# A change to a kernel

A Trainium2 kernel in Tile for eight cores. Each change is traced through the code before it is run; then its result is given, and at the end why.

## The inputs

From the reference program:

~~~python
D_MODEL = 1024
BATCH = 1
SEQ = 512
DEPTH = 2
N_MEM = 256
N_MIXERS = 2
N_GLA = (DEPTH + 1) // 2
N_CONV = DEPTH // 2
GLA_HEADS = 4
GLA_DK = 128
GLA_DV = 256
GLA_QK = GLA_HEADS * GLA_DK
GLA_V = GLA_HEADS * GLA_DV
GLA_GATE_RANK = 16
GLA_GATE_NORM = 16.0
GLA_CHUNK = 64
CONV_CH = D_MODEL
CONV_WIDTH = 31
MEM_HEADS = 4
MEM_DH = 128
MEM_W = MEM_HEADS * MEM_DH
D_FF = 2816
ALPHA = (2 * DEPTH) ** 0.25
BETA = (8 * DEPTH) ** -0.25
LN_EPS = 1e-5
RMS_EPS = 1e-6
GLA_IN = 2 * GLA_QK + 2 * GLA_V + GLA_GATE_RANK + MEM_W
GLA_OUT_IN = GLA_V + MEM_W
CONV_IN = 2 * CONV_CH + MEM_W
CONV_OUT_IN = CONV_CH + MEM_W
kernel_name = "hybrid_gla_conformer_deepnorm_memory"
_drawn_inputs = setup_float32
def setup_float32(seed: int = 0) -> dict:
    key = jax.random.key(0)
    ks = jax.random.split(key, 20)
    nrm = lambda k, shape, s: jax.random.normal(k, shape, jnp.float32) * s
    return {
        "x": nrm(ks[0], (BATCH, SEQ, D_MODEL), 1.0),
        "mem": nrm(ks[1], (BATCH, N_MEM, D_MODEL), 1.0),
        "ln_g": 1.0 + nrm(ks[2], (DEPTH, 3, D_MODEL), 0.01),
        "ln_b": nrm(ks[3], (DEPTH, 3, D_MODEL), 0.01),
        "ffn1_w_gu": nrm(ks[4], (DEPTH, D_MODEL, 2 * D_FF), D_MODEL ** -0.5),
        "ffn1_w_down": nrm(ks[5], (DEPTH, D_FF, D_MODEL), BETA * D_FF ** -0.5),
        "ffn2_w_gu": nrm(ks[6], (DEPTH, D_MODEL, 2 * D_FF), D_MODEL ** -0.5),
        "ffn2_w_down": nrm(ks[7], (DEPTH, D_FF, D_MODEL), BETA * D_FF ** -0.5),
        "mem_w_kv": nrm(ks[8], (DEPTH, D_MODEL, 2 * MEM_W), D_MODEL ** -0.5),
        "gla_w_in": nrm(ks[9], (N_GLA, D_MODEL, GLA_IN), D_MODEL ** -0.5),
        "gla_w_gate2": nrm(ks[10], (N_GLA, GLA_GATE_RANK, GLA_QK), GLA_GATE_RANK ** -0.5),
        "gla_b_gate": nrm(ks[11], (N_GLA, GLA_QK), 0.01),
        "gla_g_onorm": 1.0 + nrm(ks[12], (N_GLA, GLA_DV), 0.01),
        "gla_w_out": nrm(ks[13], (N_GLA, GLA_OUT_IN, D_MODEL), BETA * GLA_OUT_IN ** -0.5),
        "conv_w_in": nrm(ks[14], (N_CONV, D_MODEL, CONV_IN), D_MODEL ** -0.5),
        "conv_w_dw": nrm(ks[15], (N_CONV, CONV_WIDTH, CONV_CH), CONV_WIDTH ** -0.5),
        "conv_b_dw": nrm(ks[16], (N_CONV, CONV_CH), 0.01),
        "conv_ln_g": 1.0 + nrm(ks[17], (N_CONV, CONV_CH), 0.01),
        "conv_ln_b": nrm(ks[18], (N_CONV, CONV_CH), 0.01),
        "conv_w_out": nrm(ks[19], (N_CONV, CONV_OUT_IN, D_MODEL), BETA * CONV_OUT_IN ** -0.5),
    }
def setup_float32(seed=0):
    import zlib
    import numpy as np
    out = dict(_drawn_inputs(seed))
    spreads = {}
    factors = {'gla_w_gate2': 3.108,
     'gla_b_gate': 24.252,
     'gla_g_onorm': 55.629,
     'conv_b_dw': 8.0,
     'conv_ln_g': 53.668,
     'conv_ln_b': 54.165,
     'mem': 3.328,
     'mem_w_kv': 3.24}
    for name, (base, spread) in spreads.items():
        noise = np.random.default_rng([zlib.crc32(name.encode()), seed]).standard_normal(out[name].shape)
        drawn = base * np.exp(spread * noise) if base else spread * noise
        out[name] = __import__('jax').numpy.asarray(drawn.astype(out[name].dtype))
    for name, factor in factors.items():
        out[name] = (out[name] * factor).astype(out[name].dtype)
    return out
def setup_inputs():
    return {k: jnp.asarray(v).astype(jnp.bfloat16) for k, v in setup_float32(0).items()}
~~~

## The kernel

This version passes the check below. Parts that the changes do not touch are left out, as marked.

~~~python
from concourse import mybir
import concourse.bass as bass
BF = mybir.dt.bfloat16
F32 = mybir.dt.float32
I32 = mybir.dt.int32
ALU = mybir.AluOpType
ACT = mybir.ActivationFunctionType
GROUPS = [list(range(8))]
D = 1024
KC = 8
NH = 2
T = 256
J = 32
FF = 352
FW = (128, 128, 96)
ALPHA = 4.0 ** 0.25
# ... lines 17 to 22 stand in the diff
def input_shard_spec():
    return {
# ... lines 25 to 33 left out
class Kernel:
    def __init__(self, tc, ins, outs):
        self.tc, self.nc, self.ins, self.outs = tc, tc.nc, ins, outs
    def bank(self, name, dtype=F32, tag="mm"):
        n = 512 if dtype == F32 else 1024
        return (self.psA if tag == "mm" else self.psB).tile([128, n], dtype, name=name, tag=tag)
# ... lines 40 to 46 left out
        self.kv = xt.tile([128, 8, 2, 256], BF, name="kv")
        outs = [t for p in self.xr_bufs for t in p] + self.yr_bufs + self.gdst + self.cdst + [self.kv]
        self.ctx = self.tc.collective(replica_groups=GROUPS, shared_outs=[t[:] for t in outs], sems=N_SEMS)
        self.cc = self.ctx.__enter__()
# ... lines 51 to 54 left out
    def send(self, dst, src, **pattern):
        recv = self.cc.sems[self.sent]
        inc = self.cc.remote_dma_broadcast_einops(dst, src, remote_sem=recv, **pattern)
        self.cc.wait_inc(recv, inc, acquire=[dst])
        if self.sent == 0:
            self.ctx.__exit__(None, None, None)
        self.sent += 1
    def allgather(self, dst, src):
# ... lines 63 to 76 stand in the diff
        dn = self.wff.tile([128, 3, D], BF, name=f"{name}dn{l}", tag="dn")
        src = ins[f"{name}_w_gu"][l].rearrange("(c p) (two f) -> p c two f", p=128, two=2)
        cols = self.pid * FF
# ... lines 80 to 96 stand in the diff
        w = self.wmix.tile([128, 4, KC, 128], BF, name="gla_in")
        self.load_cols(w[:, 0], src, (pid >> 1) * 128, 128)
        self.load_cols(w[:, 1], src, (pid >> 1) * 128 + 512, 128)
        self.load_cols(w[:, 2], src, pid * 128 + 1024, 128)
        self.load_cols(w[:, 3], src, pid * 128 + 2048, 128)
        self.gla_in = w
    def load_qm(self, l):
        nc, ins = self.nc, self.ins
# ... lines 105 to 118 stand in the diff
        w = self.setup.tile([128, 2, KC, 128], BF, name="conv_in", tag="m_in")
# ... lines 120 to 146 stand in the diff
        nc.scalar.activation(out=m2[:], in_=mean, func=ACT.Square)
        v = self.small.tile([128, J], F32, name=f"{name}_v", tag="v")
        nc.vector.scalar_tensor_tensor(out=v[:], in0=e2, scalar=LN_EPS, in1=m2[:],
                                       op0=ALU.add, op1=ALU.subtract)
# ... lines 151 to 160 stand in the diff
        nc.vector.tensor_tensor(out=out, in0=t3[:], in1=b.unsqueeze(2).to_broadcast([128, KC, J]),
                                op=ALU.add)
    def residual_norm(self, h, ps, l, i):
# ... lines 164 to 169 left out
        zz = self.ztmp.tile([128, KC, 2, J], BF, name=f"{name}_zz", tag="zz")
# ... lines 171 to 179 left out
        self.xo[h] = xb[:]
# ... lines 181 to 186 left out
    def ffn(self, h, weights, l, i, chunk_outer=False):
        nc = self.nc
        gu, dn = weights
        name = f"f{l}{i}{h}"
        xr = self.xr[h]
        hid = self.hpool.tile([128, 3, T], BF, name=f"{name}_h", tag="hid")
        pss = [[None, None] for _ in range(3)]
        def bank(j, ab):
            if chunk_outer:
                pss[j][ab] = self.bank(f"{name}_gu{j}{ab}")[:, 0:T]
            elif ab == 0:
                p = self.bank(f"{name}_gu{j}")
# ... lines 199 to 215 stand in the diff
                    bank(j, ab)
            for c in range(KC):
# ... lines 218 to 226 stand in the diff
                for ab in range(2):
# ... lines 228 to 262 stand in the diff
        wkv = self.wmix.tile([128, 2, KC, 128], BF, name="wkv")
        for l in range(2):
            self.load(out=wkv[:, l], in_=ins["mem_w_kv"][l].rearrange("(c p) n -> p c n", p=128))
        m_in = self.setup.tile([128, 2, D], BF, name="m_in", tag="m_in")
        self.load(out=m_in[:], in_=ins["mem"][0].rearrange("(a p) d -> p a d", p=128))
        self.wkv, self.m_in = wkv, m_in
    def mem_kv(self):
        nc = self.nc
        wkv, m_in = self.wkv, self.m_in
        mt = self.setup.tile([128, KC, 256], BF, name="mt", tag="mt")
# ... lines 273 to 285 stand in the diff
        self.allgather(kv[:].rearrange("p r l m -> p r (l m)"), own[:].rearrange("p l m -> p (l m)"))
        yield
        self.v = []
        for l in range(2):
            v = self.wmix.tile([128, 2, 4, 128], BF, name=f"v{l}")
            pt = self.bank(f"v_ps{l}", BF)
# ... lines 292 to 298 stand in the diff
    def mem_attention(self, h, wqm, l, cat):
        nc = self.nc
        name = f"ma{l}{h}"
        xo = self.xo[h]
# ... lines 303 to 316 stand in the diff
        nc.vector.tensor_reduce(out=mx[:], in_=sc[:, 0:256], axis=mybir.AxisListType.X, op=ALU.max)
        nb = self.at.tile([128, 1], F32, name=f"{name}_nb", tag="manb")
        nc.vector.tensor_scalar(out=nb[:], in0=mx[:], scalar1=-scale, scalar2=None, op0=ALU.mult)
# ... lines 320 to 322 left out
        rs = self.at.tile([128, 1], F32, name=f"{name}_rs", tag="mars")
        nc.vector.reciprocal(out=rs[:], in_=sm[:])
        pn = self.at.tile([128, 256], BF, name=f"{name}_pn", tag="mapn")
        nc.vector.tensor_scalar(out=pn[:], in0=p[:], scalar1=rs[:], scalar2=None, op0=ALU.mult)
# ... lines 327 to 342 stand in the diff
        src = ins["gla_w_in"][0].rearrange("(c p) n -> p c n", p=128)
        wa = self.setup.tile([128, KC, 16], BF, name="wa", tag="wa")
        self.load(out=wa[:], in_=src[:, :, 3072:3088])
        w2 = self.setup.tile([16, 128], BF, name="w2", tag="w2")
# ... lines 347 to 353 stand in the diff
        for s in range(2):
# ... lines 355 to 361 stand in the diff
        mask = self.const.tile([128, 128], BF, name="att_mask")
        nc.gpsimd.memset(mask[:], 1.0)
# ... lines 364 to 367 left out
        keep = self.const.tile([128, T], BF, name="scan_keep")
        nc.gpsimd.memset(keep[:], 1.0)
# ... lines 370 to 377 stand in the diff
        xr = self.xr[h]
        name = f"gla{h}"
        g = self.gtmp
# ... lines 381 to 387 stand in the diff
        nc.scalar.activation(out=ab[:], in_=ps_g[:, 0:T], func=ACT.Abs, bias=self.b_gate)
        em = g.tile([128, T], F32, name=f"{name}_em", tag="g2")
        nc.scalar.activation(out=em[:], in_=ab[:], func=ACT.Exp, scale=-1.0)
        ln = g.tile([128, T], F32, name=f"{name}_ln", tag="g0")
# ... lines 392 to 409 left out
        qe = g.tile([128, T], BF, name=f"{name}_qe", tag="gqe")
        nc.vector.scalar_tensor_tensor(out=qe[:], in0=ps_qk[:, 0:T], scalar=128 ** -0.5, in1=e1[:],
                                       op0=ALU.mult, op1=ALU.mult)
        ke = g.tile([128, T], BF, name=f"{name}_ke", tag="gke")
        nc.vector.tensor_tensor(out=ke[:], in0=ps_qk[:, T:2 * T], in1=e2[:], op=ALU.mult)
        kd = g.tile([128, T], BF, name=f"{name}_kd", tag="gkd")
        last = e1[:].rearrange("p (n t) -> p n t", t=64)[:, :, 63:64]
        nc.vector.tensor_tensor(out=kd[:].rearrange("p (n t) -> p n t", t=64),
                                in0=ke[:].rearrange("p (n t) -> p n t", t=64),
                                in1=last.to_broadcast([128, T // 64, 64]), op=ALU.mult)
        yield
# ... lines 421 to 427 stand in the diff
        ps_r = self.bank(f"{name}_r")
        project(ps_r[:, 0:T], lambda c: w[:, 3, c])
        th = g.tile([128, T], F32, name=f"{name}_th", tag="g5")
        nc.scalar.activation(out=th[:], in_=ps_r[:, 0:T], func=ACT.Tanh, scale=0.5)
        tg = g.tile([128, T], F32, name=f"{name}_tg", tag="g6")
        nc.vector.tensor_scalar(out=tg[:], in0=th[:], scalar1=1.0, scalar2=self.g_half, op0=ALU.add, op1=ALU.mult)
        nc.vector.tensor_tensor(out=src[:, :, 1], in0=tg[:].rearrange("p (s j) -> p s j", j=J),
                                in1=ps_r[:, 0:T].rearrange("p (s j) -> p s j", j=J), op=ALU.mult)
# ... lines 436 to 483 stand in the diff
        self.got[h] = dst
        yield
    def gla_owner(self, h, cat, wout, l):
        nc = self.nc
        name = f"glo{h}"
        g = self.gtmp
        got = self.got[h]
        o, gs = got[:, :, 0], got[:, :, 1]
        sq = g.tile([128, 8, J], BF, name=f"{name}_sq", tag="osq")
        nc.scalar.activation(out=sq[:], in_=o, func=ACT.Square)
# ... lines 494 to 505 stand in the diff
                                    in1=rb, op=ALU.mult)
        yield
        yield from self.out_proj(h, cat, wout, l)
# ... lines 509 to 524 stand in the diff
    def conv_mix(self, h):
        nc = self.nc
        xr = self.xr[h]
        name = f"cv{h}"
        w = self.conv_in
# ... lines 530 to 536 stand in the diff
                nc.scalar.activation(out=th[:], in_=ps[:, T:2 * T], func=ACT.Tanh, scale=0.5)
                yield
        u0 = 30 + h * T
        nc.vector.scalar_tensor_tensor(out=self.ubuf[:, u0:u0 + T], in0=th[:], scalar=1.0, in1=ps[:, 0:T],
                                       op0=ALU.add, op1=ALU.mult)
        yield
# ... lines 543 to 549 stand in the diff
        src = self.ex.tile([128, 8, J], BF, name=f"{name}_src", tag="csrc")
        nc.scalar.activation(out=src[:], in_=po[:, 0:T].rearrange("p (s j) -> p s j", j=J), func=ACT.Identity,
                             bias=self.b_dw)
        self.alltoall(dst[:], src[:])
        self.got[h] = dst
        yield
    def conv_owner(self, h, cat, wout, l):
        nc = self.nc
        name = f"co{h}"
        got = self.got[h]
        zz = self.ztmp.tile([128, KC, 2, J], BF, name=f"{name}_zz", tag="zz")
        nc.scalar.activation(out=zz[:, :, 1], in_=got[:], func=ACT.Square)
        nc.vector.tensor_copy(zz[:, :, 0], got[:])
        n2 = self.ztmp.tile([128, KC, J], F32, name=f"{name}_n", tag="z")
        self.layer_norm(got[:], zz, self.cg_half, self.cb_half, n2[:], name)
        th = self.ztmp.tile([128, KC, J], F32, name=f"{name}_th", tag="t2")
        nc.scalar.activation(out=th[:], in_=n2[:], func=ACT.Tanh)
        nc.vector.scalar_tensor_tensor(out=cat[:, 0:8], in0=th[:], scalar=1.0, in1=n2[:], op0=ALU.add, op1=ALU.mult)
        yield
        yield from self.out_proj(h, cat, wout, l)
    def out_proj(self, h, cat, wout, l):
        nc = self.nc
# ... lines 572 to 595 stand in the diff
            nc.vector.tensor_copy(dst[:, 0:2], src[:, 0:2])
            nc.scalar.copy(out=dst[:, 2:4], in_=src[:, 2:4])
        self.xr[h] = xr
        xo = self.xpool.tile([128, KC, J], BF, name=f"xo0_{h}", tag=f"xb{h}")
        nc.vector.tensor_copy(xo[:].unsqueeze(1), xr[:, bass.ds(self.pid_v, 1)])
        self.xo[h] = xo[:]
    def constants(self):
        nc = self.nc
        from concourse.masks import make_identity
        self.ident = self.const.tile([128, 128], BF, name="ident")
        make_identity(nc, self.ident[:])
        self.quarter = self.const.tile([128, 128], BF, name="quarter")
        nc.vector.tensor_scalar(out=self.quarter[:], in0=self.ident[:], scalar1=0.25, scalar2=None, op0=ALU.mult)
        self.mean_w = self.const.tile([128, 128], BF, name="mean_w")
        nc.vector.memset(self.mean_w[:], 1.0 / D)
        self.rms_w = self.const.tile([128, 128], BF, name="rms_w")
        nc.vector.memset(self.rms_w[:], 1.0 / 256)
    def load_vectors(self):
# ... lines 614 to 631 stand in the diff
        nc.vector.tensor_scalar(out=half[:], in0=vec[:, 96:116], scalar1=0.5, scalar2=None, op0=ALU.mult)
        neg = self.const.tile([128, 1], F32, name="vec_neg")
        nc.vector.tensor_scalar(out=neg[:], in0=vec[:, 112:113], scalar1=-1.0, scalar2=None, op0=ALU.mult)
# ... lines 635 to 637 left out
    def store(self, h):
        nc = self.nc
        out = self.outs[0][0]
# ... lines 641 to 647 stand in the diff
        every = self.next_xr(h)[:].rearrange("p r c j -> p r (c j)")
# ... lines 649 to 653 left out
    def run(self):
# ... lines 655 to 657 left out
        with ExitStack() as st:
            pool = lambda n, b: st.enter_context(tc.sbuf_pool(name=n, bufs=b))
# ... lines 660 to 673 stand in the diff
            self.emit()
    def emit(self):
        nc = self.nc
# ... lines 677 to 752 stand in the diff
    Kernel(tc, ins, outs).run()
~~~

## The check

Each version is built for the chip and then run in the instruction-level simulator with its race detector on. The run must end, and the outputs must be finite and agree with the reference within bounds. A version can fail by a data race, a semaphore race, a deadlock, NaN or inf, wrong values, a read of memory that it has not written, or a refusal by the build. The simulator fills memory that was never written with NaN and refuses most reads of bytes that still belong to an earlier tile. Tile gives a tile its slot at its first write; tiles of one tag take their slots in the order in which the code first writes them, while other ready work may be reordered; a deadlock over slots is found when the kernel is built.

## Change 1, to the kernel above

~~~diff
--- before.py
+++ after.py
@@ -17,6 +17,7 @@
 LN_EPS = 1e-5
 RMS_EPS = 1e-6
 RSQRT_MAGIC = float(0x5F3759DF)
+RS_C, RS_A, RS_B = 0.37557039339563963, -3.334235360461588, 4.9968522774814685
 ALL = ("core_a", "core_b", "hbm")
 IN_FLIGHT = 4
 N_SEMS = 25
@@ -63,14 +64,26 @@
         self.send(dst, src, repeat="R p f -> S p R f")
     def alltoall(self, dst, src):
         self.send(dst, src, rearrange="R p S f -> S p R f")
+    def matmul(self, *args, **kw):
+        self.last_mm = self.nc.tensor.matmul(*args, **kw)
+    def transpose(self, *args):
+        self.last_mm = self.nc.tensor.transpose(*args)
     def load(self, out, in_):
         d = self.nc.sync.dma_start(out=out, in_=in_)
         if len(self.loads) >= IN_FLIGHT:
-            self.tc.add_manual_dep(
-                d.ins, self.loads[-IN_FLIGHT].ins.name,
-                mybir.DependencyInfo(mybir.DependencyClass.Sync, mybir.DependencyReason.DATA), reason="load pacing")
+            self.after(d, self.loads[-IN_FLIGHT])
         self.loads.append(d)
         return d
+    def after(self, later, earlier):
+        self.tc.add_manual_dep(
+            later.ins, earlier.ins.name,
+            mybir.DependencyInfo(mybir.DependencyClass.Sync, mybir.DependencyReason.DATA), reason="load pacing")
+    def later(self, out, in_):
+        self.waiting.append((out, in_))
+    def pump(self, n=1):
+        for _ in range(min(n, len(self.waiting))):
+            out, in_ = self.waiting.pop(0)
+            self.after(self.nc.sync.dma_start(out=out, in_=in_), self.last_mm)
     def load_ffn(self, name, l, by_chunk=False):
         nc, ins = self.nc, self.ins
         gu = self.wff.tile([128, KC, 2, FF], BF, name=f"{name}gu{l}", tag="gu")
@@ -80,17 +93,20 @@
         if by_chunk:
             for c in range(KC):
                 self.load(out=gu[:, c], in_=src[:, c, :, bass.ds(cols, FF)])
+                if c == 3:
+                    self.load_x(1)
         else:
-            for s in range(2):
-                for ab in range(2):
-                    self.load(out=gu[:, 4 * s:4 * s + 4, ab],
-                                      in_=src[:, 4 * s:4 * s + 4, ab, bass.ds(cols, FF)])
+            for ab in range(2):
+                for s in range(2):
+                    self.later(out=gu[:, 4 * s:4 * s + 4, ab],
+                               in_=src[:, 4 * s:4 * s + 4, ab, bass.ds(cols, FF)])
         wd = ins[f"{name}_w_down"][l]
         for k in range(3):
-            self.load(out=dn[0:FW[k], k], in_=wd[k * 128:k * 128 + FW[k]])
+            (self.load if by_chunk else self.later)(out=dn[0:FW[k], k], in_=wd[k * 128:k * 128 + FW[k]])
         return gu, dn
     def load_cols(self, tile_ap, src, col, width):
-        self.load(out=tile_ap, in_=src[:, :, bass.ds(col, width)])
+        for s in range(2):
+            self.later(out=tile_ap[:, 4 * s:4 * s + 4], in_=src[:, 4 * s:4 * s + 4, bass.ds(col, width)])
     def load_gla(self):
         nc, ins, pid = self.nc, self.ins, self.pid
         src = ins["gla_w_in"][0].rearrange("(c p) n -> p c n", p=128)
@@ -105,14 +121,14 @@
         src = ins["gla_w_in" if l == 0 else "conv_w_in"][0].rearrange("(c p) n -> p c n", p=128)
         c0 = 3088 if l == 0 else 2048
         w = (self.wmix if l == 0 else self.setup).tile([128, KC, 512], BF, name=f"wqm{l}", tag="wqm0" if l == 0 else "x_in")
-        for s in range(2):
-            self.load(out=w[:, 4 * s:4 * s + 4], in_=src[:, 4 * s:4 * s + 4, c0:c0 + 512])
+        for s in range(4):
+            self.later(out=w[:, 2 * s:2 * s + 2], in_=src[:, 2 * s:2 * s + 2, c0:c0 + 512])
         return w
     def load_out(self, l):
         src = self.ins["gla_w_out" if l == 0 else "conv_w_out"][0].rearrange("(k p) d -> p k d", p=128)
         w = self.wout.tile([128, 12, D], BF, name=f"wout{l}", tag="wout")
-        for k in (8, 10, 0, 2, 4, 6):
-            self.load(out=w[:, k:k + 2], in_=src[:, k:k + 2])
+        for k in (8, 9, 10, 11, 0, 1, 2, 3, 4, 5, 6, 7):
+            self.later(out=w[:, k], in_=src[:, k])
         return w
     def load_conv(self):
         src = self.ins["conv_w_in"][0].rearrange("(c p) n -> p c n", p=128)
@@ -120,27 +136,22 @@
         self.load_cols(w[:, 0], src, self.pid * 128, 128)
         self.load_cols(w[:, 1], src, self.pid * 128 + 1024, 128)
         self.conv_in = w
-    def rsqrt_newton(self, v, n, name):
-        nc = self.nc
-        y = self.small.tile([128, n], F32, name=f"{name}_y0", tag=f"rs_y{n}")
+    def rsqrt(self, v, n, name):
+        nc = self.nc
+        t = lambda k: self.small.tile([128, n], F32, name=f"{name}_{k}", tag=f"rs_{k}{n}")
+        y, q, w, p, r = t("y"), t("q"), t("w"), t("p"), t("r")
         nc.vector.tensor_scalar(out=y[:].bitcast(I32), in0=v.bitcast(I32), scalar1=-0.5,
                                 scalar2=RSQRT_MAGIC, op0=ALU.mult, op1=ALU.add)
-        for _ in range(2):
-            q = self.small.tile([128, n], F32, name=f"{name}_q", tag=f"rs_q{n}")
-            nc.vector.tensor_tensor(out=q[:], in0=y[:], in1=y[:], op=ALU.mult)
-            u = self.small.tile([128, n], F32, name=f"{name}_u", tag=f"rs_u{n}")
-            nc.vector.scalar_tensor_tensor(out=u[:], in0=q[:], scalar=-0.5, in1=v,
-                                           op0=ALU.mult, op1=ALU.mult)
-            y2 = self.small.tile([128, n], F32, name=f"{name}_y", tag=f"rs_y{n}")
-            nc.vector.scalar_tensor_tensor(out=y2[:], in0=u[:], scalar=1.5, in1=y[:],
-                                           op0=ALU.add, op1=ALU.mult)
-            y = y2
-        return y
+        nc.vector.tensor_tensor(out=q[:], in0=y[:], in1=y[:], op=ALU.mult)
+        nc.vector.tensor_tensor(out=w[:], in0=q[:], in1=v, op=ALU.mult)
+        nc.vector.scalar_tensor_tensor(out=p[:], in0=w[:], scalar=RS_A, in1=w[:], op0=ALU.add, op1=ALU.mult)
+        nc.vector.scalar_tensor_tensor(out=r[:], in0=p[:], scalar=RS_B, in1=y[:], op0=ALU.add, op1=ALU.mult)
+        return r
     def layer_norm(self, z, zz, g, b, out, name):
         nc = self.nc
         st = self.bank(f"{name}_st", tag="ln")
         for c in range(KC):
-            nc.tensor.matmul(st[:, 0:2 * J], lhsT=self.mean_w[:], rhs=zz[:, c],
+            self.matmul(st[:, 0:2 * J], lhsT=self.mean_w[:], rhs=zz[:, c],
                              start=c == 0, stop=c == KC - 1)
         mean, e2 = st[:, 0:J], st[:, J:2 * J]
         m2 = self.small.tile([128, J], F32, name=f"{name}_m2", tag="m2")
@@ -151,10 +162,10 @@
         t1 = self.ztmp.tile([128, KC, J], F32, name=f"{name}_t1", tag="t1")
         nc.vector.tensor_tensor(out=t1[:], in0=z, in1=mean.unsqueeze(1).to_broadcast([128, KC, J]),
                                 op=ALU.subtract)
-        rstd = self.rsqrt_newton(v[:], J, name)
+        rstd = self.rsqrt(v[:], J, name)
         t2 = self.ztmp.tile([128, KC, J], F32, name=f"{name}_t2", tag="t2")
-        nc.vector.tensor_tensor(out=t2[:], in0=t1[:], in1=g.unsqueeze(2).to_broadcast([128, KC, J]),
-                                op=ALU.mult)
+        nc.vector.scalar_tensor_tensor(out=t2[:], in0=t1[:], scalar=RS_C,
+                                       in1=g.unsqueeze(2).to_broadcast([128, KC, J]), op0=ALU.mult, op1=ALU.mult)
         t3 = self.ztmp.tile([128, KC, J], F32, name=f"{name}_t3", tag="t1")
         nc.vector.tensor_tensor(out=t3[:], in0=t2[:],
                                 in1=rstd[:].unsqueeze(1).to_broadcast([128, KC, J]), op=ALU.mult)
@@ -199,17 +210,20 @@
                 pss[j] = [p[:, 0:T], p[:, T:2 * T]]
         def mm(j, ab, c):
             w = FW[j]
-            nc.tensor.matmul(pss[j][ab][0:w], lhsT=gu[:, c, ab, j * 128:j * 128 + w], rhs=xr[:, :, c, :],
+            self.matmul(pss[j][ab][0:w], lhsT=gu[:, c, ab, j * 128:j * 128 + w], rhs=xr[:, :, c, :],
                              start=c == 0, stop=c == KC - 1)
-        def act(j):
+        us = [None] * 3
+        def gate(j):
             w = FW[j]
-            a, b = pss[j][0][0:w], pss[j][1][0:w]
-            th = self.hpool.tile([128, T], F32, name=f"{name}_th", tag="th")
+            a = pss[j][0][0:w]
+            th = self.hpool.tile([128, T], F32, name=f"{name}_th{j}", tag="th")
             nc.scalar.activation(out=th[0:w], in_=a, func=ACT.Tanh, scale=0.5)
-            u = self.hpool.tile([128, T], F32, name=f"{name}_u", tag="u")
-            nc.vector.scalar_tensor_tensor(out=u[0:w], in0=th[0:w], scalar=1.0, in1=a,
+            us[j] = self.hpool.tile([128, T], F32, name=f"{name}_u{j}", tag="u")
+            nc.vector.scalar_tensor_tensor(out=us[j][0:w], in0=th[0:w], scalar=1.0, in1=a,
                                            op0=ALU.add, op1=ALU.mult)
-            nc.vector.tensor_tensor(out=hid[0:w, j], in0=u[0:w], in1=b, op=ALU.mult)
+        def up(j):
+            w = FW[j]
+            nc.vector.tensor_tensor(out=hid[0:w, j], in0=us[j][0:w], in1=pss[j][1][0:w], op=ALU.mult)
         if chunk_outer:
             for j in range(3):
                 for ab in range(2):
@@ -218,9 +232,12 @@
                 for j in range(3):
                     for ab in range(2):
                         mm(j, ab, c)
+                if c in (3, 5):
+                    yield
             for j in range(3):
-                act(j)
-            for _ in range(6):
+                gate(j)
+                up(j)
+            for _ in range(4):
                 yield
         else:
             for j in range(3):
@@ -228,35 +245,49 @@
                     bank(j, ab)
                     for c in range(KC):
                         mm(j, ab, c)
-                    if ab == 1:
-                        act(j)
+                    (up if ab else gate)(j)
                     yield
         ysrc = self.ex.tile([128, 8, KC, J], BF, name=f"{name}_ys", tag="ysrc")
         yr = self.yr_bufs[h]
-        for c2 in range(4):
-            ps = self.bank(f"{name}_y{c2}")
+        banks = [None] * 4
+        def down(c2, ks):
+            if ks[0] == 0:
+                banks[c2] = self.bank(f"{name}_y{c2}")
+            for k in ks:
+                for cc in range(2):
+                    c, w = 2 * c2 + cc, FW[k]
+                    self.matmul(banks[c2][:, cc * T:(cc + 1) * T], lhsT=dn[0:w, k, c * 128:(c + 1) * 128],
+                                rhs=hid[0:w, k], start=k == 0 and cc == 0, stop=k == 2, skip_group_check=True)
+        def evac(c2):
             for cc in range(2):
-                c = 2 * c2 + cc
-                for k in range(3):
-                    w = FW[k]
-                    nc.tensor.matmul(ps[:, cc * T:(cc + 1) * T], lhsT=dn[0:w, k, c * 128:(c + 1) * 128],
-                                     rhs=hid[0:w, k], start=k == 0, stop=k == 2)
-            dst = ysrc[:, :, 2 * c2:2 * c2 + 2, :]
-            src = ps[:].rearrange("p (c s j) -> p s c j", c=2, j=J)
-            if c2 % 2 == 0:
-                nc.scalar.copy(out=dst, in_=src)
-            else:
-                nc.vector.tensor_copy(dst, src)
-            if c2 == 3:
-                self.alltoall(yr[:], ysrc[:].rearrange("p s c j -> p s (c j)"))
-            yield
+                dst = ysrc[:, :, 2 * c2 + cc, :]
+                src = banks[c2][:, cc * T:(cc + 1) * T].rearrange("p (s j) -> p s j", j=J)
+                if cc:
+                    nc.scalar.copy(out=dst, in_=src)
+                else:
+                    nc.vector.tensor_copy(dst, src)
+        down(0, (0, 1))
+        down(1, (0, 1))
+        yield
+        down(0, (2,))
+        evac(0)
+        down(1, (2,))
+        evac(1)
+        yield
+        down(2, (0, 1, 2))
+        evac(2)
+        yield
+        down(3, (0, 1, 2))
+        evac(3)
+        self.alltoall(yr[:], ysrc[:].rearrange("p s c j -> p s (c j)"))
+        yield
         self.yr[h] = yr
     def ffn_norm(self, h, l, i):
         nc = self.nc
         yr = self.yr[h]
         ps = self.bank(f"fs{l}{i}{h}", tag="ln")
         for r in range(8):
-            nc.tensor.matmul(ps[:, 0:KC * J], lhsT=self.quarter[:], rhs=yr[:, r], start=r == 0, stop=r == 7)
+            self.matmul(ps[:, 0:KC * J], lhsT=self.quarter[:], rhs=yr[:, r], start=r == 0, stop=r == 7)
         yield from self.residual_norm(h, ps[:, 0:KC * J], l, i)
     def load_mem(self):
         ins = self.ins
@@ -273,13 +304,13 @@
         for a in range(2):
             pt = self.bank(f"mt_ps{a}", BF)
             for c in range(KC):
-                nc.tensor.transpose(pt[:, c * 128:(c + 1) * 128], m_in[:, a, c * 128:(c + 1) * 128], self.ident[:])
+                self.transpose(pt[:, c * 128:(c + 1) * 128], m_in[:, a, c * 128:(c + 1) * 128], self.ident[:])
             nc.vector.tensor_copy(mt[:, :, a * 128:(a + 1) * 128], pt[:].rearrange("p (c t) -> p c t", c=KC))
         own = self.setup.tile([128, 2, 256], BF, name="kv_own", tag="kv_own")
         ps = self.bank("kv_ps")
         for l in range(2):
             for c in range(KC):
-                nc.tensor.matmul(ps[:, l * 256:(l + 1) * 256], lhsT=wkv[:, l, c], rhs=mt[:, c],
+                self.matmul(ps[:, l * 256:(l + 1) * 256], lhsT=wkv[:, l, c], rhs=mt[:, c],
                                  start=c == 0, stop=c == KC - 1)
         nc.scalar.copy(out=own[:], in_=ps[:].rearrange("p (l m) -> p l m", l=2))
         kv = self.kv
@@ -292,7 +323,7 @@
             ptv = pt[:].rearrange("p (k h d) -> p k h d", k=2, h=4)
             for k in range(2):
                 for hd in range(4):
-                    nc.tensor.transpose(ptv[:, k, hd], kv[:, 4 + hd, l, k * 128:(k + 1) * 128], self.ident[:])
+                    self.transpose(ptv[:, k, hd], kv[:, 4 + hd, l, k * 128:(k + 1) * 128], self.ident[:])
             nc.vector.tensor_copy(v[:], ptv)
             self.v.append(v)
         yield
@@ -303,14 +334,14 @@
         ps = self.bank(f"{name}_q", tag="mm")
         for hd in range(4):
             for c in range(KC):
-                nc.tensor.matmul(ps[:, hd * J:(hd + 1) * J], lhsT=wqm[:, c, hd * 128:(hd + 1) * 128], rhs=xo[:, c],
+                self.matmul(ps[:, hd * J:(hd + 1) * J], lhsT=wqm[:, c, hd * 128:(hd + 1) * 128], rhs=xo[:, c],
                                  start=c == 0, stop=c == KC - 1)
         q = self.at.tile([128, 4, J], BF, name=f"{name}_qs", tag="maq")
-        nc.vector.tensor_copy(q[:], ps[:, 0:128].rearrange("p (h j) -> p h j", h=4))
+        nc.scalar.copy(out=q[:], in_=ps[:, 0:128].rearrange("p (h j) -> p h j", h=4))
         yield
         sc = self.bank(f"{name}_s", tag="mm")
         for hd in range(4):
-            nc.tensor.matmul(sc[hd * J:(hd + 1) * J, 0:256], lhsT=q[:, hd], rhs=self.kv[:, hd, l],
+            self.matmul(sc[hd * J:(hd + 1) * J, 0:256], lhsT=q[:, hd], rhs=self.kv[:, hd, l],
                              start=True, stop=True, tile_position=(0, hd * J))
         scale = 128 ** -0.5
         mx = self.at.tile([128, 1], F32, name=f"{name}_mx", tag="mamx")
@@ -327,16 +358,16 @@
         yield
         pt = self.bank(f"{name}_pt", BF, tag="mm")
         for k in range(2):
-            nc.tensor.transpose(pt[:, k * 128:(k + 1) * 128], pn[:, k * 128:(k + 1) * 128], self.ident[:])
+            self.transpose(pt[:, k * 128:(k + 1) * 128], pn[:, k * 128:(k + 1) * 128], self.ident[:])
         pts = self.at.tile([128, 2, 128], BF, name=f"{name}_pts", tag="mapts")
-        nc.vector.tensor_copy(pts[:], pt[:, 0:256].rearrange("p (k t) -> p k t", k=2))
+        nc.scalar.copy(out=pts[:], in_=pt[:, 0:256].rearrange("p (k t) -> p k t", k=2))
         yield
         o = self.bank(f"{name}_o", tag="mm")
         for hd in range(4):
             for k in range(2):
-                nc.tensor.matmul(o[:, hd * J:(hd + 1) * J], lhsT=self.v[l][:, k, hd],
+                self.matmul(o[:, hd * J:(hd + 1) * J], lhsT=self.v[l][:, k, hd],
                                  rhs=pts[:, k, hd * J:(hd + 1) * J], start=k == 0, stop=k == 1)
-        nc.vector.tensor_copy(cat[:, 8:12], o[:, 0:128].rearrange("p (h j) -> p h j", h=4))
+        nc.scalar.copy(out=cat[:, 8:12], in_=o[:, 0:128].rearrange("p (h j) -> p h j", h=4))
         yield
     def gla_prep(self):
         nc, ins = self.nc, self.ins
@@ -347,7 +378,7 @@
         self.load(out=w2[:], in_=ins["gla_w_gate2"][0])
         pt = self.bank("wa_ps", BF)
         for c in range(KC):
-            nc.tensor.transpose(pt[0:16, c * 128:(c + 1) * 128], wa[:, c], self.ident[:])
+            self.transpose(pt[0:16, c * 128:(c + 1) * 128], wa[:, c], self.ident[:])
         wat = self.setup.tile([16, D], BF, name="wat", tag="mt")
         nc.vector.tensor_copy(wat[:], pt[0:16, :])
         wg = self.wmix.tile([128, KC, 128], BF, name="wg")
@@ -355,7 +386,7 @@
             ps = self.bank(f"wg_ps{s}")
             for c in range(4):
                 cc = 4 * s + c
-                nc.tensor.matmul(ps[:, c * 128:(c + 1) * 128], lhsT=wat[:, cc * 128:(cc + 1) * 128], rhs=w2[:],
+                self.matmul(ps[:, c * 128:(c + 1) * 128], lhsT=wat[:, cc * 128:(cc + 1) * 128], rhs=w2[:],
                                  start=True, stop=True)
             nc.vector.tensor_copy(wg[:, 4 * s:4 * s + 4], ps[:].rearrange("p (c n) -> p c n", c=4))
         self.wg = wg
@@ -370,8 +401,6 @@
         for n in range(T // 64):
             nc.gpsimd.memset(keep[:, n * 64:n * 64 + 1], 0.0)
         self.keep = keep
-        self.vm = self.const.tile([128, 2, 2, 128], BF, name="vm")
-        nc.gpsimd.memset(self.vm[:], 0.0)
         self.state = self.const.tile([128, 128], F32, name="state")
     def gla_mix(self, h):
         nc = self.nc
@@ -381,7 +410,7 @@
         w = self.gla_in
         def project(ps, lhs):
             for c in range(KC):
-                nc.tensor.matmul(ps, lhsT=lhs(c), rhs=xr[:, :, c, :], start=c == 0, stop=c == KC - 1)
+                self.matmul(ps, lhsT=lhs(c), rhs=xr[:, :, c, :], start=c == 0, stop=c == KC - 1)
         ps_g = self.bank(f"{name}_g")
         project(ps_g[:, 0:T], lambda c: self.wg[:, c])
         ab = g.tile([128, T], F32, name=f"{name}_ab", tag="g0")
@@ -421,7 +450,7 @@
         ps_v = self.bank(f"{name}_v")
         project(ps_v[:, 0:T], lambda c: w[:, 2, c])
         vt = g.tile([128, T], BF, name=f"{name}_vt", tag="gvt")
-        nc.vector.tensor_copy(vt[:], ps_v[:, 0:T])
+        nc.scalar.copy(out=vt[:], in_=ps_v[:, 0:T])
         yield
         src = self.ex.tile([128, 8, 2, J], BF, name=f"{name}_src", tag="gsrc")
         dst = self.gdst[h]
@@ -436,48 +465,48 @@
         yield
         pv = self.bank(f"{name}_pv", BF)
         for i in range(2):
-            nc.tensor.transpose(pv[:, i * 128:(i + 1) * 128], vt[:, i * 128:(i + 1) * 128], self.ident[:])
+            self.transpose(pv[:, i * 128:(i + 1) * 128], vt[:, i * 128:(i + 1) * 128], self.ident[:])
         v = g.tile([128, 2, 128], BF, name=f"{name}_vs", tag="gv")
         nc.vector.tensor_copy(v[:], pv[:, 0:256].rearrange("p (i d) -> p i d", i=2))
-        vm = self.vm
-        for e in range(2):
-            nc.vector.tensor_copy(vm[64 * e:64 * e + 64, :, e], v[64 * e:64 * e + 64])
         yield
         ps_a = self.bank(f"{name}_a")
         for i in range(2):
-            nc.tensor.matmul(ps_a[:, i * 128:(i + 1) * 128], lhsT=ke[:, i * 128:(i + 1) * 128],
+            self.matmul(ps_a[:, i * 128:(i + 1) * 128], lhsT=ke[:, i * 128:(i + 1) * 128],
                              rhs=qe[:, i * 128:(i + 1) * 128], start=True, stop=True)
         pt = self.bank(f"{name}_kt", BF)
         for i in range(2):
-            nc.tensor.transpose(pt[:, i * 128:(i + 1) * 128], kd[:, i * 128:(i + 1) * 128], self.ident[:])
+            self.transpose(pt[:, i * 128:(i + 1) * 128], kd[:, i * 128:(i + 1) * 128], self.ident[:])
         kt = g.tile([128, 2, 128], BF, name=f"{name}_kts", tag="gkt")
         nc.scalar.copy(out=kt[:], in_=pt[:, 0:256].rearrange("p (i d) -> p i d", i=2))
         at = g.tile([128, 2, 128], BF, name=f"{name}_at", tag="gat")
         nc.vector.tensor_tensor(out=at[:], in0=ps_a[:, 0:256].rearrange("p (i t) -> p i t", i=2),
                                 in1=self.mask[:].unsqueeze(1).to_broadcast([128, 2, 128]), op=ALU.mult)
         yield
-        ps_u = self.bank(f"{name}_u")
+        ps_u = [self.bank(f"{name}_u{e}") for e in range(2)]
         for i in range(2):
-            nc.tensor.matmul(ps_u[:, i * 256:(i + 1) * 256], lhsT=kt[:, i], rhs=vm[:, i], start=True, stop=True)
+            for e in range(2):
+                rows = slice(64 * e, 64 * e + 64)
+                self.matmul(ps_u[e][:, i * 128:(i + 1) * 128], lhsT=kt[rows, i], rhs=v[rows, i], start=True, stop=True)
+        inc = lambda n: ps_u[n % 2][:, n // 2 * 128:(n // 2 + 1) * 128]
         sb = {}
         for n in range(4):
             if h == 0 and n == 0:
-                nc.vector.tensor_copy(self.state[:], ps_u[:, 0:128])
+                nc.vector.tensor_copy(self.state[:], inc(0))
                 continue
             s = g.tile([128, 128], BF, name=f"{name}_sb{n}", tag=f"gsb{n}")
-            nc.vector.tensor_copy(s[:], self.state[:])
+            nc.scalar.copy(out=s[:], in_=self.state[:])
             sb[n] = s
             if not (h == 1 and n == 3):
                 nc.vector.scalar_tensor_tensor(out=self.state[:], in0=self.state[:], scalar=e1[:, n * 64 + 63:n * 64 + 64],
-                                               in1=ps_u[:, n * 128:(n + 1) * 128], op0=ALU.mult, op1=ALU.add)
+                                               in1=inc(n), op0=ALU.mult, op1=ALU.add)
         yield
         ps_o = self.bank(f"{name}_o")
         for i in range(2):
-            nc.tensor.matmul(ps_o[:, i * 128:(i + 1) * 128], lhsT=v[:, i], rhs=at[:, i], start=True, stop=False,
+            self.matmul(ps_o[:, i * 128:(i + 1) * 128], lhsT=v[:, i], rhs=at[:, i], start=True, stop=False,
                              skip_group_check=True)
             for n in (2 * i, 2 * i + 1):
                 if n in sb:
-                    nc.tensor.matmul(ps_o[:, n * 64:(n + 1) * 64], lhsT=sb[n][:], rhs=qe[:, n * 64:(n + 1) * 64],
+                    self.matmul(ps_o[:, n * 64:(n + 1) * 64], lhsT=sb[n][:], rhs=qe[:, n * 64:(n + 1) * 64],
                                      start=False, stop=True, skip_group_check=True)
         nc.vector.tensor_copy(src[:, :, 0], ps_o[:, 0:T].rearrange("p (s j) -> p s j", j=J))
         self.alltoall(dst[:].rearrange("p r a j -> p r (a j)"), src[:].rearrange("p s a j -> p s (a j)"))
@@ -494,12 +523,12 @@
         ps = self.bank(f"{name}_ms", tag="ln")
         sqv = sq[:].rearrange("p (hd e) j -> p e hd j", e=2)
         for e in range(2):
-            nc.tensor.matmul(ps[:, 0:4 * J], lhsT=self.rms_w[:], rhs=sqv[:, e], start=e == 0, stop=e == 1)
+            self.matmul(ps[:, 0:4 * J], lhsT=self.rms_w[:], rhs=sqv[:, e], start=e == 0, stop=e == 1)
         v = g.tile([128, 4 * J], F32, name=f"{name}_v", tag="ov")
         nc.vector.tensor_scalar(out=v[:], in0=ps[:, 0:4 * J], scalar1=RMS_EPS, scalar2=None, op0=ALU.add)
         y = g.tile([128, 8, J], F32, name=f"{name}_og", tag="oy")
-        nc.vector.tensor_tensor(out=y[:], in0=o, in1=gs, op=ALU.mult)
-        rs = self.rsqrt_newton(v[:], 4 * J, name)
+        nc.vector.scalar_tensor_tensor(out=y[:], in0=o, scalar=RS_C, in1=gs, op0=ALU.mult, op1=ALU.mult)
+        rs = self.rsqrt(v[:], 4 * J, name)
         rb = rs[:].rearrange("p (hd j) -> p hd j", j=J)
         for e in range(2):
             nc.vector.tensor_tensor(out=cat[:, e:8:2], in0=y[:].rearrange("p (hd e) j -> p e hd j", e=2)[:, e],
@@ -509,16 +538,18 @@
     def conv_prep(self):
         nc, ins = self.nc, self.ins
         wd = self.setup.tile([31, 128], BF, name="wdw", tag="wdw")
-        nc.scalar.dma_start(out=wd[:], in_=ins["conv_w_dw"][0])
+        nc.gpsimd.dma_start(out=wd[:], in_=ins["conv_w_dw"][0])
         yield
         pt = self.bank("wd_ps", BF)
-        nc.tensor.transpose(pt[:, 0:31], wd[:], self.ident[0:31, 0:31])
+        self.transpose(pt[:, 0:31], wd[:], self.ident[0:31, 0:31])
         wt = self.const.tile([128, 31], F32, name="wdt")
         nc.vector.tensor_scalar(out=wt[:], in0=pt[:, 0:31], scalar1=0.5, scalar2=None, op0=ALU.mult)
         dg = self.wmix.tile([128, 31, 128], BF, name="diag")
+        self.diag = dg
         for k in range(31):
-            nc.vector.tensor_scalar(out=dg[:, k], in0=self.ident[:], scalar1=wt[:, k:k + 1], scalar2=None, op0=ALU.mult)
-        self.diag = dg
+            nc.scalar.mul(dg[:, k], self.ident[:], wt[:, k:k + 1])
+            if k % 3 == 2:
+                yield
         self.ubuf = self.const.tile([128, 30 + NH * T], BF, name="ubuf")
         nc.gpsimd.memset(self.ubuf[:, 0:30], 0.0)
         yield
@@ -530,7 +561,7 @@
         ps = self.bank(f"{name}_ag")
         for s in (1, 0):
             for c in range(KC):
-                nc.tensor.matmul(ps[:, s * T:(s + 1) * T], lhsT=w[:, s, c], rhs=xr[:, :, c, :],
+                self.matmul(ps[:, s * T:(s + 1) * T], lhsT=w[:, s, c], rhs=xr[:, :, c, :],
                                  start=c == 0, stop=c == KC - 1)
             if s == 1:
                 th = self.gtmp.tile([128, T], F32, name=f"{name}_th", tag="g5")
@@ -543,7 +574,7 @@
         dst = self.cdst[h]
         po = self.bank(f"{name}_o")
         for k in range(31):
-            nc.tensor.matmul(po[:, 0:T], lhsT=self.diag[:, k], rhs=self.ubuf[:, h * T + k:h * T + k + T],
+            self.matmul(po[:, 0:T], lhsT=self.diag[:, k], rhs=self.ubuf[:, h * T + k:h * T + k + T],
                              start=k == 0, stop=k == 30)
             if k == 15:
                 yield
@@ -572,24 +603,22 @@
         ps = self.bank(f"op{l}{h}", tag="ln")
         for c in range(KC):
             for n, k in enumerate((8, 9, 10, 11, 0, 1, 2, 3, 4, 5, 6, 7)):
-                nc.tensor.matmul(ps[:, c * J:(c + 1) * J], lhsT=wout[:, k, c * 128:(c + 1) * 128], rhs=cat[:, k],
+                self.matmul(ps[:, c * J:(c + 1) * J], lhsT=wout[:, k, c * 128:(c + 1) * 128], rhs=cat[:, k],
                                  start=n == 0, stop=n == 11)
             if c == 3:
                 yield
         yield from self.residual_norm(h, ps[:, 0:KC * J], l, 1)
-    def load_x(self):
-        nc = self.nc
-        self.x_in = self.setup.tile([128, 4, D], BF, name="x_in", tag="x_in")
+    def load_x(self, h):
         src = self.ins["x"][0].rearrange("(a p) d -> p a d", p=128)
-        for a in range(4):
-            (nc.scalar if a % 2 else nc.sync).dma_start(out=self.x_in[:, a], in_=src[:, a])
+        for a in (2 * h, 2 * h + 1):
+            (self.nc.scalar if a % 2 else self.nc.sync).dma_start(out=self.x_in[:, a], in_=src[:, a])
     def transpose_x(self, h):
         nc = self.nc
         xr = self.next_xr(h)
         for i in range(2):
             pt = self.bank(f"xt_ps{h}{i}", BF)
             for c in range(KC):
-                nc.tensor.transpose(pt[:, c * 128:(c + 1) * 128], self.x_in[:, 2 * h + i, c * 128:(c + 1) * 128],
+                self.transpose(pt[:, c * 128:(c + 1) * 128], self.x_in[:, 2 * h + i, c * 128:(c + 1) * 128],
                                     self.ident[:])
             dst = xr[:, 4 * i:4 * i + 4]
             src = pt[:].rearrange("p (c r j) -> p r c j", c=KC, j=J)
@@ -614,18 +643,18 @@
         nc, ins = self.nc, self.ins
         rows = self.setup.tile([128, 128], BF, name="rows", tag="rows")
         nc.vector.memset(rows[:], 0.0)
-        nc.scalar.dma_start(out=rows[0:48], in_=ins["ln_g"].rearrange("l i (c p) -> (l i c) p", p=128))
-        nc.scalar.dma_start(out=rows[48:96], in_=ins["ln_b"].rearrange("l i (c p) -> (l i c) p", p=128))
-        nc.scalar.dma_start(out=rows[96:104], in_=ins["conv_ln_g"].rearrange("l (c p) -> (l c) p", p=128))
-        nc.scalar.dma_start(out=rows[104:112], in_=ins["conv_ln_b"].rearrange("l (c p) -> (l c) p", p=128))
-        nc.scalar.dma_start(out=rows[112:113], in_=ins["gla_b_gate"][:, :])
-        nc.scalar.dma_start(out=rows[113:114], in_=ins["conv_b_dw"][:, :])
-        nc.scalar.dma_start(out=rows[114:115], in_=ins["gla_g_onorm"][:, :])
+        nc.gpsimd.dma_start(out=rows[0:48], in_=ins["ln_g"].rearrange("l i (c p) -> (l i c) p", p=128))
+        nc.gpsimd.dma_start(out=rows[48:96], in_=ins["ln_b"].rearrange("l i (c p) -> (l i c) p", p=128))
+        nc.gpsimd.dma_start(out=rows[96:104], in_=ins["conv_ln_g"].rearrange("l (c p) -> (l c) p", p=128))
+        nc.gpsimd.dma_start(out=rows[104:112], in_=ins["conv_ln_b"].rearrange("l (c p) -> (l c) p", p=128))
+        nc.gpsimd.dma_start(out=rows[112:113], in_=ins["gla_b_gate"][:, :])
+        nc.gpsimd.dma_start(out=rows[113:114], in_=ins["conv_b_dw"][:, :])
+        nc.gpsimd.dma_start(out=rows[114:115], in_=ins["gla_g_onorm"][:, :])
         self.rows = rows
     def vectors(self):
         nc, rows = self.nc, self.rows
         pt = self.bank("rows_ps", BF)
-        nc.tensor.transpose(pt[:, 0:128], rows[:], self.ident[:])
+        self.transpose(pt[:, 0:128], rows[:], self.ident[:])
         vec = self.const.tile([128, 128], F32, name="vec")
         nc.vector.tensor_copy(vec[:], pt[:, 0:128])
         half = self.const.tile([128, 20], F32, name="vec_half")
@@ -641,7 +670,7 @@
         pt = self.bank(f"st_ps{h}", tag="ln")
         for c in range(KC):
             s, k = c // 2, c % 2
-            nc.tensor.matmul(pt[s * J:(s + 1) * J, k * 128:(k + 1) * 128], lhsT=self.xo[h][:, c], rhs=self.ident[:],
+            self.matmul(pt[s * J:(s + 1) * J, k * 128:(k + 1) * 128], lhsT=self.xo[h][:, c], rhs=self.ident[:],
                              start=True, stop=True, tile_position=(0, s * J))
         own = self.ex.tile([128, 256], BF, name=f"st_own{h}", tag="st_own")
         nc.vector.tensor_copy(own[:], pt[:, 0:256])
@@ -660,14 +689,14 @@
             self.const, self.wmix, self.wout = pool("const", 1), pool("wmix", 1), pool("wout", 1)
             self.wff = pool("wff", 2)
             self.setup = pool("setup", 1)
-            self.small, self.ztmp = pool("small", 4), pool("ztmp", 2)
+            self.small, self.ztmp = pool("small", 2), pool("ztmp", 2)
             self.xpool, self.hpool = pool("xpool", 2), pool("hpool", 2)
             self.ex, self.at, self.gtmp = pool("ex", 2), pool("at", 1), pool("gtmp", 1)
             self.catp = pool("cat", 2)
             self.psA = st.enter_context(tc.psum_pool(name="psA", bufs=6))
             self.psB = st.enter_context(tc.psum_pool(name="psB", bufs=2))
             self.xr, self.xo, self.yr, self.got = [None] * NH, [None] * NH, [None] * NH, [None] * NH
-            self.loads = []
+            self.loads, self.waiting = [], []
             self.xt = pool("xt", 1)
             self.open_exchanges()
             st.enter_context(tc.manual_schedule(engines={E.PE, E.Pool}))
@@ -677,76 +706,82 @@
         def do(gen, n=1):
             for _ in range(n):
                 next(gen)
+                self.pump()
         def done(gen):
             for _ in gen:
-                pass
+                self.pump()
         def weave(main, side, at):
             k = 0
             for _ in main:
                 k += 1
+                self.pump()
                 do(side, at.get(k, 0))
         cat = lambda l, h: self.catp.tile([128, 12, J], BF, name=f"cat{l}{h}", tag="cat")
-        SIDE = {3: 1, 5: 1}
-        self.load_x()
+        SIDE = {3: 1, 4: 1}
+        self.x_in = self.setup.tile([128, 4, D], BF, name="x_in", tag="x_in")
+        self.load_x(0)
+        warm = self.small.tile([128, 1], F32, name="warm", tag="warm")
+        nc.vector.memset(warm[:], 0.0)
+        nc.scalar.activation(out=warm[:], in_=warm[:], func=ACT.Tanh)
         self.pid = nc.sync.partition_id()
         self.pid_v = nc.vector.partition_id()
+        self.constants()
+        pw = self.bank("warm_ps")
+        for _ in range(24):
+            self.matmul(pw[:, 0:128], lhsT=self.mean_w[:], rhs=self.rms_w[:], start=True, stop=True)
         f1 = self.load_ffn("ffn1", 0, by_chunk=True)
-        self.constants()
         self.load_vectors()
         conv_prep = self.conv_prep()
         do(conv_prep)
         self.load_mem()
         self.load_gla()
+        wqm0 = self.load_qm(0)
         self.transpose_x(0)
+        fa = self.ffn(0, f1, 0, 0, chunk_outer=True)
+        do(fa, 2)
         self.transpose_x(1)
-        done(self.ffn(0, f1, 0, 0, chunk_outer=True))
+        done(fa)
         self.vectors()
         kv = self.mem_kv()
         do(kv)
         self.gla_prep()
-        wqm0 = self.load_qm(0)
         wout0 = self.load_out(0)
         f2 = self.load_ffn("ffn2", 0)
-        na = self.ffn_norm(0, 0, 0)
-        weave(self.ffn(1, f1, 0, 0), na, {2: 1, 4: 1})
+        self.pump(3)
+        weave(self.ffn(1, f1, 0, 0), self.ffn_norm(0, 0, 0), SIDE)
         do(kv)
         self.load_conv()
         wqm1 = self.load_qm(1)
         nb = self.ffn_norm(1, 0, 0)
         ca, cb = cat(0, 0), cat(0, 1)
-        ma, mb = self.mem_attention(0, wqm0, 0, ca), None
-        ga = self.gla_mix(0)
-        do(ma); do(ga); do(ma); do(ga)
-        do(nb); do(ga, 2); do(nb); do(ma); do(ga); do(ma); do(ga)
-        mb = self.mem_attention(1, wqm0, 0, cb)
-        do(mb)
-        done(conv_prep)
-        do(ga); do(mb); do(ga); do(mb); do(ga); do(mb)
+        ma, mb = self.mem_attention(0, wqm0, 0, ca), self.mem_attention(1, wqm0, 0, cb)
+        ga, gb = self.gla_mix(0), self.gla_mix(1)
+        oa, ob = self.gla_owner(0, ca, wout0, 0), self.gla_owner(1, cb, wout0, 0)
+        do(ga, 3); do(nb); do(ga); do(nb); do(ga); do(ma); do(ga, 2); do(ma); do(ga); do(ma); do(ga); do(ma)
+        do(gb, 2); do(oa); do(gb); do(oa, 2); do(gb); do(oa); do(gb, 2); do(gb); do(mb); do(gb); do(mb); do(gb)
+        do(mb, 2)
         f3 = self.load_ffn("ffn1", 1)
-        gb = self.gla_mix(1)
-        do(gb, 2)
-        oa = self.gla_owner(0, ca, wout0, 0)
-        do(gb); do(oa); do(gb, 2); do(oa, 2); do(gb); do(oa)
-        do(gb, 3)
-        ob = self.gla_owner(1, cb, wout0, 0)
-        weave(self.ffn(0, f2, 0, 2), ob, {2: 1, 4: 2, 6: 1})
+        fa = self.ffn(0, f2, 0, 2)
+        do(fa); do(ob); do(fa); do(ob, 2); do(fa); do(ob); do(conv_prep)
+        for _ in fa:
+            self.pump()
+            do(conv_prep)
         wout1 = self.load_out(1)
         weave(self.ffn(1, f2, 0, 2), self.ffn_norm(0, 0, 2), SIDE)
+        done(conv_prep)
         f4 = self.load_ffn("ffn2", 1)
         weave(self.ffn(0, f3, 1, 0), self.ffn_norm(1, 0, 2), SIDE)
         weave(self.ffn(1, f3, 1, 0), self.ffn_norm(0, 1, 0), SIDE)
         nb = self.ffn_norm(1, 1, 0)
         ca, cb = cat(1, 0), cat(1, 1)
-        ma = self.mem_attention(0, wqm1, 1, ca)
-        va = self.conv_mix(0)
-        do(ma); do(va); do(ma); do(va); do(nb); do(va); do(nb); do(ma); do(va); do(ma)
-        mb = self.mem_attention(1, wqm1, 1, cb)
-        do(mb)
-        vb = self.conv_mix(1)
-        oa = self.conv_owner(0, ca, wout1, 1)
-        do(mb); do(oa); do(mb); do(vb, 2); do(mb); do(oa, 2); do(vb, 2); do(oa)
-        ob = self.conv_owner(1, cb, wout1, 1)
-        weave(self.ffn(0, f4, 1, 2), ob, {1: 1, 3: 2, 5: 1})
+        ma, mb = self.mem_attention(0, wqm1, 1, ca), self.mem_attention(1, wqm1, 1, cb)
+        va, vb = self.conv_mix(0), self.conv_mix(1)
+        oa, ob = self.conv_owner(0, ca, wout1, 1), self.conv_owner(1, cb, wout1, 1)
+        do(va, 2); do(ma); do(nb); do(va); do(nb); do(va); do(ma, 3)
+        do(vb, 2); do(oa); do(vb, 2); do(oa, 2); do(mb); do(oa); do(mb, 2); do(ob); do(mb)
+        do(ob, 2)
+        self.pump(len(self.waiting))
+        weave(self.ffn(0, f4, 1, 2), ob, {1: 1})
         weave(self.ffn(1, f4, 1, 2), self.ffn_norm(0, 1, 2), SIDE)
         done(self.ffn_norm(1, 1, 2))
 def kernel(tc, ins, outs):
~~~

### Trace

**Step 1. Inventory, in diff order.**
- New constants `RS_C, RS_A, RS_B`.
- `matmul`/`transpose` wrappers record `last_mm`; `after`, `later` and `pump` defer weight loads behind the latest PE instruction.
- `load_ffn`: the chunk path calls `load_x(1)` at c == 3; the other path uses `later`, split by ab then s.
- `load_cols`, `load_qm`, `load_out`: split smaller and deferred.
- `rsqrt` replaces Newton; the factor RS_C moves into `layer_norm` t2 and `gla_owner` y.
- `ffn`: `act` becomes `gate`/`up`; the chunk path yields at c 3 and 5; `down`/`evac` interleave two accumulations per bank.
- `mem_kv`, `mem_attention`, `gla_prep`: wrappers, with some copies moved to ScalarE.
- `gla_mix`: `vm` removed; `ps_u` becomes two banks with 64-row operands.
- `conv_prep`: the diagonal built on ScalarE, with yields.
- `load_x(h)` split; vector loads on the gpsimd queue; `small` bufs 4 to 2.
- `emit`: warm-up, new order, `transpose_x(1)` between parts of the first ffn.

**Step 2. The rsqrt fit.** Is the new formula still a reciprocal root? With w = v·y², r = ((w + RS_A)·w + RS_B)·y. At w = 1: 1 − 3.33424 + 4.99685 = 2.66262, times 0.37557 gives 1.0000. Both users multiply by `RS_C`, in `t2` and in `y`. Nothing is lost there. Tags y, q, w, p, r each have two slots, and each tile's reads lie within its own call or the statement after it, so `small` at two is enough.

**Step 3. Deferred loads: is a weight read before its DMA is issued?** `load_gla` queues 4·2 = 8 and `load_qm(0)` queues 4, so 12. The chunked ffn yields 2 + 4 + 4 = 10 times, pumping 10; `do(kv)` makes 11. One remains; `load_out(0)` adds 12 and `load_ffn` adds 4 + 3 = 7, total 20. `pump(3)`, then ten yields of the second ffn and two side steps leave 5. All of gla_in, wqm0 and wout0 have gone by then. `load_conv` adds 4 and `load_qm(1)` adds 4, giving 13, and the long `do` lines before `fa = self.ffn(0, f2, 0, 2)` pump far more than that. Anything still queued before the last two ffn weaves is flushed by `self.pump(len(self.waiting))`. `last_mm` is first set by the warm matmuls, ahead of any non-empty queue. These printed counts leave no unwritten weight.

**Step 4. Generator counts.** A bare `next` past the end would raise. `ga` is advanced 3+1+1+2+1+1 = 9 and previously also 9; `gb` 2+1+1+2+1+1+1 = 9; `ma` and `mb` 4 each, against four printed yields in the attention code. `oa` has 1+2+1 = 4. `conv_prep` yields 1 + 10 + 1 = 12; it is advanced once early, once beside the ffn, then once for each of the seven remaining ffn yields, 9 in all, and `done` finishes it. No overrun.

**Step 5. `down` with one start per bank.** Does `start=k == 0 and cc == 0` lose a partial sum? The first matmul clears the bits of the whole 2 KiB bank across the quadrants written; with 128 output columns of weights that is all four. The matmul k=0, cc=1 finds clear bits and overwrites; k=1 and k=2 add in both halves. The Trainium skill's PSUM page gives exactly this as a working idiom: first_mm only on the first matmul in the bank, groups on disjoint columns. The arithmetic stands.

**Step 6. Two engines on one bank.** `evac` reads cc=0 on VectorE and cc=1 on ScalarE from one bank, and `gate` reads columns 0:T before PE writes T:2T. These could collide, but both are accesses to one PSUM tile, and Tile orders any pair of two engines on the same bank of a tensor. Time is lost, not data.

**Step 7. `ps_u` by row halves.** `kt[rows, i]` and `v[rows, i]` start at partitions 0 and 64, the same for both operands. Row tiles at 0 and 64 may run together, and different row tiles of one tiling mode may not write the same bank and quadrant at the same time; here e picks `ps_u[e]`, a separate bank. `inc(n)` picks bank n%2, columns (n//2)·128, matching chunk n = 2i + e. The old `vm` reads are all gone.

**Step 8. The first ffn cut open.** The trip is:
`do(fa, 2)`, then `self.transpose_x(1)`, then `done(fa)`.
With `chunk_outer=True`, the loop over j in 0..2 and ab in 0..1 calls `bank(j, ab)`, and each call runs `pss[j][ab] = self.bank(f"{name}_gu{j}{ab}")[:, 0:T]`. That is six tiles, tag "mm", from `psA`, whose pool has `bufs=6`.

At c = 0 the six matmuls are the first writes, so all six slots are taken (`warm_ps` and the `xt_ps0*` banks free theirs after their last accesses). At c = 3 the generator yields; at c = 5 it yields again. Chunks 6 and 7 are not yet issued, and `gate`/`up`, the only readers of these banks, stand after the loop.

**Step 9. What does `transpose_x(1)` need then?** `pt = self.bank(f"xt_ps{h}{i}", BF)` uses the default tag "mm", so it too comes from `psA`: `(self.psA if tag == "mm" else self.psB)`. It is a seventh live tile among six slots. Its first write, the PE transpose, needs one of the six gu slots back. The earliest release is `f000_gu00`, after `gate(0)` reads it. That needs matmul (j=0, ab=0, c=7), which the code writes after the transposes.

Could PE take the c = 6 and 7 matmuls first? `st.enter_context(tc.manual_schedule(engines={E.PE, E.Pool}))` names PE as manually scheduled, which by its name and use keeps PE in written order. Transposes wait for a slot, the slot waits for `gate(0)`, `gate(0)` waits for c = 7, and c = 7 waits behind the transposes. A closed cycle.

**Step 10. Does any line break the cycle?** In the earlier code both `transpose_x` calls precede the ffn, so the six banks were never held across them. `psB` has two slots under tag "ln", but `transpose_x` does not pass that tag. No printed line releases a gu bank before `gate`.

**Step 11. Remaining places.** `nc.scalar.mul(dg[:, k], self.ident[:], wt[:, k:k + 1])` takes a [128, 1] scale, which ScalarE's affine accepts. `warm` is set to zero before its Tanh. `load_x(1)` writes x_in before `transpose_x(1)` reads it. `mean_w` and `rms_w` are written by `constants()` before the warm matmuls.

**Step 12. Weighing.** The slot cycle of steps 8 to 10 follows from counts, 6 held plus 1 wanted against 6, and does not depend on timing. It would be met while slots are assigned at build time, before any simulation. The one reservation is that the behaviour of `manual_schedule` is inferred from its name; a scheduler free to move PE work could escape. The forecast is a deadlock over the "mm" slots.

Verdict before the run: it deadlocks (chance of passing: 5 in 100).

### Result

The version deadlocked.

~~~text
concourse.bass_interp.DeadlockException: Deadlock detected!
Tile xt_ps10_306 (needed by I-307, InstMatmult from kernel.py::70) is waiting for a slot of tag 'mm' of pool 'psA' (bufs=6); all of that tag's slots are held by f000_gu00_262, f000_gu01_263, f000_gu10_264, f000_gu11_265, f000_gu20_266, f000_gu21_267.
If the tiles on a line above must be live at the same time, raise bufs= for their tag or give some of them another tag.
Core 0, ins I-308, InstMatmult from kernel.py::70 deadlocked waiting for instruction I-307, InstMatmult from kernel.py::70 to start in instruction I-308
Core 0, ins I-309, InstMatmult from kernel.py::70 deadlocked waiting for instruction I-308, InstMatmult from kernel.py::70 to start in instruction I-309
~~~

## Trying a fix

Steps 8 to 10 found this fault. The message's xt_ps10_306, needed by I-307, is the seventh "mm" tile they describe, and f000_gu00_262 to f000_gu20_266 and f000_gu21_267 are the six holders of psA. The transpose banks of x belong in psB, idle there.

~~~diff
--- before.py
+++ after.py
@@ -617,5 +617,5 @@
         xr = self.next_xr(h)
         for i in range(2):
-            pt = self.bank(f"xt_ps{h}{i}", BF)
+            pt = self.bank(f"xt_ps{h}{i}", BF, tag="ln")
             for c in range(KC):
                 self.transpose(pt[:, c * 128:(c + 1) * 128], self.x_in[:, 2 * h + i, c * 128:(c + 1) * 128],
~~~

The four xt_ps tiles now take turns in the two "ln" slots of psB. No norm or projection bank is live yet, and each tile frees its slot once the copies into xr are issued behind its own transposes, so no gu bank is needed. PSUM stays at 6 + 2 banks, each 2 KiB. The remaining risk is a second fault in the long new order of emit, which the build had not reached. Chance of passing: 80 in 100.

The patched version passed the check.

The run confirms that psB serves both calls of `transpose_x` and that no second fault was hidden; the patched version was not run on a chip. The patch cures the fault and leaves the order of the change as it is, with `transpose_x(1)` still between the parts of the first ffn. It gives up only the use of `psA` for these tiles, also in `transpose_x(0)`, which did not need it. The forecast's "once the copies into xr are issued" is loose at best: a slot returns when those copies have read the tile.

## Why change 1 failed

Tiles of one tag share its pool's slots, and a slot returns only after the last use of the tile that holds it. PE work written between a generator's yields therefore cannot wait for a slot that is freed only behind PE instructions the generator writes after resuming, because PE keeps the written order under `manual_schedule`. Before the change both `transpose_x` calls preceded the ffn, so its six banks were never held across them.

On a chip. The build stops while the instructions are being ordered, so no program exists and nothing reaches a chip.

The trace in hindsight. Steps 8 and 9 decided it. Step 9 took PE's written order from the name `manual_schedule`; the deadlock itself, with PE instructions each waiting for the one before, removes the reservation in step 12.

Step 3 is false in "giving 13": the second `do(kv)` pumps one more, so 5 becomes 4 and the eight added entries give 12. Step 2 is false in "the statement after it": `rstd` is read in the `t3` statement, after the `t2` one. Neither touches the outcome.

To carry over. When a change places other work at a new yield inside a generator, count the tiles of each tag, in PSUM or SBUF, that are live at that yield, and check that the inserted work's own tiles find a free slot without needing the generator's later instructions.
